# A change to a kernel

A Trainium2 kernel in raw Bass. Each change is traced through the code before it is run; then its result is given, and at the end why.

## The inputs

From the reference program:

~~~python
D_MODEL = 1024
BATCH = 1
SEQ = 1024
DEPTH = 2
N_META = 16
HEAD_DIM = 64
N_Q_HEADS = 16
N_KV_HEADS = 4
Q_PER_KV = N_Q_HEADS // N_KV_HEADS
D_ATTN = N_Q_HEADS * HEAD_DIM
D_KV = N_KV_HEADS * HEAD_DIM
WINDOW = 128
BLOCK = 128
ROPE_THETA = 10000.0
ATTN_SCALE = HEAD_DIM ** -0.5
NEG_INF = -1e30
D_SSM = D_MODEL // 2
SSM_GROUP = 16
N_SSM_GROUPS = D_SSM // SSM_GROUP
SSM_STATE = 64
DT_MIN = 1e-3
DT_MAX = 1e-1
D_FF = 4 * D_MODEL
RMS_EPS = 1e-6
D_IN = D_SSM + D_ATTN + 2 * D_KV + 2 * D_MODEL
kernel_name = "hybrid_s5_swa_sink_gated_block"
_drawn_inputs = setup_inputs
def setup_inputs(seed: int = 0) -> dict:
    key = jax.random.key(seed)
    ks = jax.random.split(key, 24)
    f32 = jnp.float32
    def nrm(k, shape, std):
        return std * jax.random.normal(k, shape, f32)
    G, N, C = N_SSM_GROUPS, SSM_STATE, SSM_GROUP
    a_im_init = math.pi * jnp.arange(N, dtype=f32)[None, None, :]
    return {
        "x": nrm(ks[0], (BATCH, SEQ, D_MODEL), 1.0),
        "meta_tokens": nrm(ks[1], (N_META, D_MODEL), 1.0),
        "norm_mix_pre": 1.0 + nrm(ks[2], (DEPTH, D_MODEL), 0.02),
        "norm_mix_post": 1.0 + nrm(ks[3], (DEPTH, D_MODEL), 0.02),
        "norm_mlp_pre": 1.0 + nrm(ks[4], (DEPTH, D_MODEL), 0.02),
        "norm_mlp_post": 1.0 + nrm(ks[5], (DEPTH, D_MODEL), 0.02),
        "w_in": nrm(ks[6], (DEPTH, D_MODEL, D_IN), D_MODEL ** -0.5),
        "ssm_a_re": -0.5 + nrm(ks[7], (DEPTH, G, N), 0.01),
        "ssm_a_im": a_im_init + nrm(ks[8], (DEPTH, G, N), 0.01),
        "ssm_log_dt": jax.random.uniform(ks[9], (DEPTH, G), f32, math.log(DT_MIN), math.log(DT_MAX)),
        "ssm_b_re": nrm(ks[10], (DEPTH, G, N, C), (2.0 * C) ** -0.5),
        "ssm_b_im": nrm(ks[11], (DEPTH, G, N, C), (2.0 * C) ** -0.5),
        "ssm_c_re": nrm(ks[12], (DEPTH, G, C, N), 0.5),
        "ssm_c_im": nrm(ks[13], (DEPTH, G, C, N), 0.5),
        "ssm_d": nrm(ks[14], (DEPTH, G, C), 1.0),
        "w_glu": nrm(ks[15], (DEPTH, D_SSM, D_SSM), D_SSM ** -0.5),
        "b_glu": nrm(ks[16], (DEPTH, D_SSM), 0.01),
        "attn_sinks": nrm(ks[17], (DEPTH, N_Q_HEADS), 0.5),
        "w_o_ssm": nrm(ks[18], (DEPTH, D_SSM, D_MODEL), D_SSM ** -0.5),
        "w_o_attn": nrm(ks[19], (DEPTH, D_ATTN, D_MODEL), D_ATTN ** -0.5),
        "w_out": nrm(ks[20], (DEPTH, D_MODEL, D_MODEL), D_MODEL ** -0.5),
        "w_up": nrm(ks[21], (DEPTH, D_MODEL, D_FF), D_MODEL ** -0.5),
        "w_down": nrm(ks[22], (DEPTH, D_FF, D_MODEL), D_FF ** -0.5),
    }
def setup_inputs(seed=0):
    import zlib
    import numpy as np
    out = dict(_drawn_inputs(seed))
    spreads = {}
    factors = {'norm_mix_post': 3.07,
     'norm_mlp_pre': 8.975,
     'norm_mlp_post': 9.74,
     'ssm_a_re': 64.0,
     'b_glu': 8.0,
     'attn_sinks': 8.0}
    for name, (base, spread) in spreads.items():
        noise = np.random.default_rng([zlib.crc32(name.encode()), seed]).standard_normal(out[name].shape)
        drawn = base * np.exp(spread * noise) if base else spread * noise
        out[name] = __import__('jax').numpy.asarray(drawn.astype(out[name].dtype))
    for name, factor in factors.items():
        out[name] = (out[name] * factor).astype(out[name].dtype)
    return out
~~~

## The kernel

This version passes the check below. Parts that the changes do not touch are left out, as marked.

~~~python
from contextlib import ExitStack
import numpy as np
import concourse.bass as bass
from concourse import mybir
P = 128
D = 1024
SEQ = 1024
NMETA = 16
DEPTH = 2
KD = D // P
L = SEQ + NMETA
NC3 = 3
CW = 348
LP = NC3 * CW
# ... lines 15 to 27 left out
DFF = 4 * D
EPS = 1e-6
SCALE = HD ** -0.5
KEYS = 288
KOFF = 144
NEG = -1e30
# ... lines 34 to 40 stand in the diff
ALU = mybir.AluOpType
ACT = mybir.ActivationFunctionType
AX = mybir.AxisListType
ds = bass.ds
def a_use(s):
    if s < 16:
        return 1 + s // 2 if s % 2 == 0 else None
    if s < 32:
# ... lines 49 to 63 stand in the diff
        base = (nc.sbuf_base + 31) // 32 * 32
        def at(name, shape, off, dt=F32):
# ... lines 66 to 71 stand in the diff
        WHI, WLO = at("w_hi", [P, 2, KD, P], 5 * TL + 2048, F32R), at("w_lo", [P, 2, KD, P], 5 * TL + 4096, F32R)
        M0 = 5 * TL + 6144
        ident = at("ident", [P, P], M0)
        ones = at("ones", [P, P], M0 + 128)
        gains = at("gains", [P, DEPTH, 4, KD], M0 + 256)
# ... lines 77 to 82 left out
        MT = at("m_tiles", [P, 4, LP], M1)
# ... lines 84 to 113 left out
        nv, ny, nt, rstd = (at(f"n_{k}", [P, LP], 2 * TL + i * LP) for i, k in enumerate(("v", "y", "t", "rstd")))
        sqr = at("sq_ring", [P, 2, LP], 2 * TL + 4 * LP)
        nx = at("n_x", [P, 2, LP], 2 * TL + 6 * LP)
# ... lines 117 to 130 left out
        PA = ctx.enter_context(nc.psum_tensor("ps_a", [P, 3, 512], F32))
        PB = ctx.enter_context(nc.psum_tensor("ps_b", [P, 3, 512], F32))
# ... lines 133 to 139 left out
        xd = dram("x_spill", (KD, P, LP))
# ... lines 141 to 143 left out
        def sem(name):
            return ctx.enter_context(nc.semaphore(name))
# ... lines 146 to 150 left out
        strip_done = sem("strip_done")
        free_a = sem("free_a")
        free_b = sem("free_b")
        init_tr = sem("init_tr")
        x_ready = sem("x_ready")
        sq_ready = sem("sq_ready")
        sq_used = sem("sq_used")
        stat_done = sem("stat_done")
        var_done = sem("var_done")
        rs0_done = sem("rs0_done")
        hx_ready = sem("hx_ready")
        hx_hi = sem("hx_hi")
# ... lines 163 to 169 stand in the diff
        u_stored = [sem("u_stored0"), sem("u_stored1")]
        rot_ready = sem("rot_ready")
        rope_done = sem("rope_done")
        pool_init = sem("pool_init")
        v_ready = sem("v_ready")
# ... lines 175 to 214 left out
        hid_ready = sem("hid_ready")
        relu_done = sem("relu_done")
        acc_done = sem("acc_done")
        passed = sem("passed")
# ... lines 219 to 232 left out
        def v3(t):
            return t.rearrange("p (c w) -> p c w", c=NC3)
        def pset(s):
            return PA if a_use(s) is not None else PB
        @block.sync
        def _(sp):
# ... lines 239 to 242 left out
            for l in range(DEPTH):
                for i in range(4):
                    sp.dma_start(gains[:, l, i, :], norms[i][l].rearrange("(k p) -> p k", p=P), allow_slow_non_contiguous=True).then_inc(const_loaded, 16)
# ... lines 246 to 249 left out
            sp.dma_start(WRAW[:, 0, :, :], W["w_in"][0:D, 0:P].rearrange("(k p) c -> p k c", p=P)).then_inc(w_loaded[0], 16)
            with sp.Fori(0, DEPTH) as l:
                S = l * STRIPS
                def strip(s, par, rows, row0, col0, ks):
                    sp.wait_ge(w_split, s + 1)
                    sp.sem_inc(passed, 1)
# ... lines 256 to 258 left out
                def tables():
                    sp.wait_ge(h_ready, l * 16 + 8)
# ... lines 261 to 279 left out
                sp.wait_ge(x_stored, 16 * (KD + 16 * l))
                for k in range(2):
                    sp.wait_ge(u_stored[k], 16 * (2 * l + 2) + 16)
                sp.sem_inc(passed, 1)
                coef_loads(l * NB)
                def attention_loads(i, last=False):
# ... lines 286 to 289 left out
                    sp.sem_inc(passed, 1)
# ... lines 291 to 295 left out
                    sp.sem_inc(passed, 1)
                    for t in range(CT):
                        sp.dma_start(Mtoe[CG * t:CG * t + CG, :, CG * t:P], Gs[0:CG, :, 0:P - CG * t]).then_inc(toe_loaded, 16)
                    if not last:
# ... lines 300 to 302 left out
                attention_loads(NB - 1, last=True)
                with sp.Fori(0, 4) as i:
                    for par in range(2):
                        strip(S + S_OA + 2 * i + par, par, W["w_oa"], l * D, (2 * i + par) * P, KD)
                with sp.Fori(0, 2) as i:
                    for par in range(2):
                        strip(S + S_GLU + 2 * i + par, par, W["w_glu"], l * 512, (2 * i + par) * P, 4)
# ... lines 310 to 319 stand in the diff
                                  q * D + (2 * i + par) * P, KD)
                    with sp.Fori(0, 4) as i:
# ... lines 322 to 327 stand in the diff
            pe.sem_inc(strip_done, 2)
            pe.sem_inc(sq_used, 2)
            pe.sem_inc(tr_done, 1)
            pe.wait_ge(const_loaded, 16 * 14)
            pe.wait_ge(xtok_loaded, 16 * (NBLK + 1))
            for k in range(KD):
                ps, fr = (PA, free_a) if k % 2 == 0 else (PB, free_b)
                pe.wait_ge(fr, k // 2 + 1)
                for n in range(NBLK):
# ... lines 337 to 352 stand in the diff
                    for c in range(NC3):
                        mm = pe.matmul(PA[:, c, 0:CW], ones[:, :], MT[:, 0, c * CW:(c + 1) * CW], start=True, stop=True)
                    mm.then_inc(stat_done, 1)
                def ksteps(ps, par, ks, rh, rl, k0, total, waits=None):
                    for k in ks:
                        if waits:
                            waits(k)
                        for t, (w, r) in enumerate(((WHI, rh), (WHI, rl), (WLO, rh))):
                            for c in range(NC3):
                                mm = pe.matmul(ps[:, c, 0:CW], w[:, par, k, :], r[:, k0 + k, c * CW:(c + 1) * CW],
                                               start=(k == 0 and t == 0), stop=(k == total - 1 and t == 2))
                    return mm
                def take(s_static, s, i2):
                    pe.wait_ge(w_split, S + s + 3)
                    if a_use(s_static) is not None:
                        pe.wait_ge(free_a, A + a_use(s_static) + i2 + 1)
                    else:
                        pe.wait_ge(free_b, B + b_use(s_static) + i2 + 1)
                def strips(s0, n, total, rh, rl, extra=0, waits=None):
                    with pe.Fori(0, n // 2) as i:
# ... lines 373 to 379 stand in the diff
                    ps = pset(S_V + par)
                    for n in range(NBLK + 1):
                        t0 = NMETA + n * P if n < NBLK else 0
                        dst = ps[:, n // 4, (n % 4) * P:(n % 4 + 1) * P]
                        for k in range(KD):
                            for t, (w, r) in enumerate(((WHI, HH), (WHI, HL), (WLO, HH))):
                                mm = pe.matmul(dst, r[:, k, t0:t0 + P], w[:, par, k, :],
                                               start=(k == 0 and t == 0), stop=(k == KD - 1 and t == 2))
                    mm.then_inc(strip_done, 1)
                pe.wait_ge(stage_qk, l * 9 + 1)
                pe.wait_ge(free_b, B + 8 + 1)
                pe.sem_inc(passed, 1)
# ... lines 392 to 397 left out
                pe.sem_inc(passed, 1)
# ... lines 399 to 404 left out
                pe.sem_inc(passed, 1)
# ... lines 406 to 440 left out
                def banks_free(un):
# ... lines 442 to 444 left out
                    pe.sem_inc(passed, 1)
# ... lines 446 to 476 left out
                def s5_c(b):
                    pe.wait_ge(s5_scan, b + 1)
                    pe.wait_ge(toe_loaded, 128 * (b + 1))
                    pe.sem_inc(passed, 1)
# ... lines 481 to 489 left out
                pe.sem_inc(passed, 1)
                def attention(i, first=False):
                    b = l * NB + i
                    for u8 in range(8):
# ... lines 494 to 499 left out
                        gi = u8 // 2
                        if u8 % 2 == 0:
                            pe.wait_ge(w_split, S + S_G + gi + 4 * i + 3)
                            pe.wait_ge(free_a, A + 9 + gi + 4 * i + 1)
                            ksteps(PA, gi % 2, range(0, 4), HH, HL, 0, KD)
                        else:
                            ksteps(PA, gi % 2, range(4, 8), HH, HL, 0, KD).then_inc(strip_done, 1)
# ... lines 507 to 515 left out
                        if not (first and u8 == 0):
                            pv(un - 1, (kv - 1) % NKV)
                        transposes(un, ev.get(u8) if u8 else None)
                attention(0, first=True)
# ... lines 520 to 524 left out
                pe.wait_ge(y_out, l * 32 + 33)
                pe.sem_inc(passed, 1)
                strips(S_OA, 8, KD, HH, HL, waits=lambda k: pe.wait_ge(ys_ready, l * KD + k + 1))
                zl = BL[:, 4:8, :]
                strips(S_GLU, 4, 4, BL, zl, waits=lambda k: pe.wait_ge(z_ready, l * 4 + k + 1))
# ... lines 530 to 543 stand in the diff
                ps, fr, u0 = (PA, free_a, A) if n % 2 == 0 else (PB, free_b, B)
                pe.wait_ge(fr, u0 + n // 2 + 1)
                for k in range(KD):
                    mm = pe.transpose(ps[:, k // 4, (k % 4) * P:(k % 4 + 1) * P],
                                      X[:, k, NMETA + n * P:NMETA + (n + 1) * P], ident[:, :])
                mm.then_inc(out_tr, 1)
        @block.scalar
        def _(act):
            for k in range(2):
                act.sem_inc(u_stored[k], 16)
            act.sem_inc(g_stored, 16)
            def w_high(s, par):
                s2 = s[1]
                act.wait_ge(w_loaded[par], 16 * (s2 + 1))
                act.wait_ge(strip_done, s[0] + 1)
                act.activation(WHI[:, par, :, :], WRAW[:, par, :, :], ACT.Copy).then_inc(w_hi, 1)
            w_high((0, 0), 0)
            act.wait_ge(const_loaded, 16 * 14)
            act.activation(bgluh[:, :, :], bglu[:, :, :], ACT.Copy, scale=0.5)
            act.wait_ge(pool_init, 1)
            for k in range(KD):
                ps, fr = (PA, free_a) if k % 2 == 0 else (PB, free_b)
                act.wait_ge(init_tr, k + 1)
                act.activation(X[:, k, NMETA:L].rearrange("p (c w) -> p c w", c=2), ps[:, 0:2, :], ACT.Copy)
                act.activation(X[:, k, 0:NMETA], ps[:, 2, 0:NMETA], ACT.Copy).then_inc(fr, 1)
# ... lines 569 to 574 stand in the diff
                def nxt(s, i):
# ... lines 576 to 609 stand in the diff
                        act.wait_ge(strip_done, S + S_U + par + 2 * i + 3)
                        act.activation(v3(ut[:, :]), pset(par)[:, :, 0:CW], ACT.Copy).then_inc(freed(par), 1)
                        act.drain()
                        act.wait_ge(u_stored[par], 16 * (2 * l + i) + 16)
                        act.activation(ust[:, par, :, :], ut[:, 0:L].rearrange("p (j t) -> p t j", t=CT),
                                       ACT.Copy).then_inc(u_copied, 1)
# ... lines 616 to 621 left out
                act.activation(T2p[:, 16:32], T1p[:, 112:128], ACT.Sin, scale=-1.0, bias=float(np.pi / 2)).then_inc(s5_e[1], 1)
                with act.Fori(0, 5) as i:
                    for par in range(2):
                        nxt(S_Q + par, i)
                        act.wait_ge(strip_done, S + S_Q + par + 2 * i + 3)
                        act.wait_ge(rope_done, l * 10 + 2 * i + par + 1)
                        for qd in range(4):
                            o, r = 32 * qd, 32 * (qd ^ 1)
                            act.activation(v3(rot[o:o + 32, :]), pset(par)[r:r + 32, :, 0:CW], ACT.Copy).then_inc(rot_ready, 1)
                act.wait_ge(pool_init, l * 5 + 6)
                for par in range(2):
                    nxt(S_V + par, 0)
                    act.wait_ge(strip_done, S + S_V + par + 3)
                    ps = pset(par)
# ... lines 636 to 639 left out
                    mm.then_inc(freed(par), 1)
# ... lines 641 to 658 left out
                act.activation(pt_sb[0:NMETA, 0, 0:2, :], PT[0][0:NMETA, 0:256].rearrange("p (a b) -> p a b", a=2),
                               ACT.Copy).then_inc(m0_done[5], 1)
# ... lines 661 to 673 left out
                def attention(i, first=False, last=False):
                    b = l * NB + i
                    for u8 in range(8):
# ... lines 677 to 686 left out
                        gi = u8 // 2
# ... lines 688 to 695 left out
                        if u8 == 0:
                            act.wait_ge(s5_pe, 3 * b + 1)
                            for ri in range(2):
                                for g2 in range(2):
                                    src = PS[0][NS * g2:NS * g2 + NS, ri * P:(ri + 1) * P].rearrange(
                                        "q (p g c) -> q p g c", p=4, g=2)[:, :, g2, :]
                                    mm = act.activation(Cc[NS * g2:NS * g2 + NS, :, ri, :], src, ACT.Copy,
                                                        scale=1.0 - 2.0 * ri)
# ... lines 704 to 706 left out
                        elif u8 == 3:
# ... lines 708 to 711 left out
                            act.activation(Min[:, :, :, :].rearrange("q p r w -> q (p r w)").rearrange("q (c w) -> q c w", c=2),
                                           PB[:, 0:2, :], ACT.Copy).then_inc(s5_ev, 1)
# ... lines 714 to 733 left out
                act.wait_ge(strip_done, S + 31 + 3)
                act.wait_ge(y_out, l * 32 + 33)
                act.sem_inc(passed, 1)
                with act.Fori(0, KD) as k:
                    act.activation(HH[:, ds(k, 1), :], QY[:, ds(k, 1), :], ACT.Copy).then_inc(ys_hi, 1)
                with act.Fori(0, 4) as i:
# ... lines 740 to 742 left out
                    act.activation(MT[:, 2, 0:L].rearrange("p (j t) -> p j t", t=CT),
                                   X[:, ds(i, 1), 0:L].rearrange("p o (t j) -> p (o j) t", t=CT), ACT.Square).then_inc(ge[0], 1)
                    act.wait_ge(ge[2], l * 4 + i + 1)
                    act.activation(MT[:, 3, 0:L], MT[:, 2, 0:L], ACT.Tanh, scale=0.7978845608028654).then_inc(ge[3], 1)
                    act.wait_ge(ev_f, l * EVF + i + 1)
                    act.activation(BL[:, ds(i, 1), :], X[:, ds(4 + i, 1), :], ACT.Copy, scale=0.5).then_inc(ev_hi, 1)
                with act.Fori(0, 2) as i:
                    for par in range(2):
                        nxt(S_GLU + par, i)
                        act.wait_ge(strip_done, S + S_GLU + par + 2 * i + 3)
                        act.activation(v3(MT[:, 2, :]), pset(par)[:, :, 0:CW], ACT.Tanh, scale=0.5,
                                       bias=bgluh[:, ds(l, 1), ds(2 * i + par, 1)].rearrange("p a b -> p (a b)")
                                       ).then_inc(freed(par), 1)
                        act.wait_ge(ev_f, l * EVF + 4 + 2 * i + par + 1)
                        act.activation(XR[:, ds(2 * i + par, 1), :], MT[:, 3:4, :], ACT.Copy, scale=0.25).then_inc(ev_hi, 1)
                with act.Fori(0, 4) as i:
                    for par in range(2):
                        nxt(S_OS + par, i)
                        act.wait_ge(ev_f, l * EVF + 8 + 2 * i + par + 1)
                        act.activation(BH[:, ds(2 * i + par, 1), :], MT[:, 3:4, :], ACT.Copy, scale=0.5).then_inc(ev_hi, 1)
                act.wait_ge(mg_ready, l * KD + KD)
                act.sem_inc(passed, 1)
                with act.Fori(0, 4) as i:
                    for par in range(2):
                        nxt(S_OUT + par, i)
                        act.wait_ge(strip_done, S + S_OUT + par + 2 * i + 3)
                        act.wait_ge(mix_acc, l * 16 + 2 * i + par + 1)
# ... lines 770 to 789 stand in the diff
                            act.activation(BH[:, ds(2 * i + par, 1), :], MT[:, 3:4, :], ACT.Copy).then_inc(ev_hi, 1)
                    with act.Fori(0, 4) as i:
                        for par in range(2):
                            nxt(S_FF + 8 + par, i + 8 * q)
                            if last:
                                t = 2 * i + par
                                if par == 0:
                                    act.wait_ge(free_a, A + a_use(S_FF + 8) + 8 * q + i + 2)
                                else:
                                    act.wait_ge(free_b, B + b_use(S_FF + 9) + 8 * q + i + 2)
                                act.wait_ge(mix_acc, l * 16 + 8 + t + 1)
                                act.activation(MT[:, 1:2, :], X[:, ds(t, 1), :], ACT.Square).then_inc(mix_sq, 1)
# ... lines 802 to 815 stand in the diff
                    act.wait_ge(out_stored[n % 2], 16 * (n // 2))
                ps, fr, u0 = (PA, free_a, DEPTH * A_PER + A_INIT) if n % 2 == 0 else (PB, free_b, DEPTH * B_PER + B_INIT)
                act.activation(OT[:, n % 2, :].rearrange("p (c w) -> p c w", c=2), ps[:, 0:2, :], ACT.Copy).then_inc(fr, 1)
                act.wait_ge(fr, u0 + n // 2 + 2)
                act.dma_start(out[n * P:(n + 1) * P, :], OT[:, n % 2, :]).then_inc(out_stored[n % 2], 16)
            for k in range(2):
                act.wait_ge(out_stored[k], 16 * (NBLK // 2))
            act.wait_ge(x_stored, 16 * (KD + 16 * DEPTH))
            act.wait_ge(g_stored, 16 * (16 * DEPTH) + 16)
            act.wait_ge(y_stored, 128 * NB * DEPTH + 128)
            for k in range(2):
                act.wait_ge(u_stored[k], 16 * 2 * DEPTH + 16)
        @block.vector
        def _(dve):
# ... lines 830 to 836 stand in the diff
            dve.sem_inc(hid_ready, 1)
            dve.sem_inc(pv_done, 1)
            def w_low(s, par):
                dve.wait_ge(w_hi, s + 1)
                dve.tensor_tensor(WLO[:, par, :, :], WRAW[:, par, :, :], WHI[:, par, :, :].bitcast(F32),
                                  ALU.subtract).then_inc(w_split, 1)
            def split_low(lo, src, hi, scale, done):
                dve.scalar_tensor_tensor(out=lo, in0=src, scalar=scale, in1=hi.bitcast(F32), op0=ALU.mult,
                                         op1=ALU.subtract).then_inc(done, 1)
            w_low(0, 0)
            dve.wait_ge(const_loaded, 16 * 14)
            with dve.Fori(0, DEPTH) as l:
                S = l * STRIPS
# ... lines 850 to 888 stand in the diff
                dve.wait_ge(tab_loaded, 64 * (l + 1))
                dve.sem_inc(passed, 1)
                def rope(par, i, s0, tile, dst):
                    w_low(S + s0 + par + 1 + 2 * i, (par + 1) % 2)
                    dve.drain()
                    dve.wait_ge(rot_ready, 4 * (l * 10 + tile + 1))
                    dve.tensor_tensor(v3(rt1[:, :]), pset(par)[:, :, 0:CW], v3(cosb[:, :]), ALU.mult).then_inc(freed(par), 1)
                    dve.tensor_tensor(rt2[:, :], rot[:, :], sinb[:, :], ALU.mult)
                    dve.drain()
                    for o, c0, c1 in dst:
                        mm = dve.tensor_tensor(o, rt1[:, c0:c1], rt2[:, c0:c1], ALU.add)
                    mm.then_inc(rope_done, 1)
                with dve.Fori(0, 4) as i:
                    for par in range(2):
                        rope(par, i, S_Q, 2 * i + par, [(QY[:, ds(2 * i + par, 1), :].rearrange("p o w -> p (o w)"), 0, LP)])
                dve.wait_ge(x_stored, 16 * (KD + 16 * l))
# ... lines 905 to 937 left out
                def attention(i, first=False):
                    for u8 in range(8):
# ... lines 940 to 943 left out
                        for g in range(4):
                            dve.wait_ge(scores_done, 4 * un + g + 1)
                            dve.scalar_tensor_tensor(out=s_sb[:, g, :], in0=PS[g % 2][:, 0:KEYS], scalar=SCALE,
                                                     in1=mask[:, :], op0=ALU.mult, op1=ALU.add).then_inc(stt_done, 1)
# ... lines 948 to 955 left out
                        if u8 % 2 == 1:
                            gi = u8 // 2
# ... lines 958 to 982 left out
                with dve.Fori(0, 4) as i:
                    for par in range(2):
                        w_low(S + S_OA + par + 1 + 2 * i, (par + 1) % 2)
                        t = 2 * i + par
                        dve.wait_ge(strip_done, S + S_OA + t + 3)
                        dve.wait_ge(gate_loaded[par], 16 * (l * 8 + i + 1))
                        dve.scalar_tensor_tensor(out=QY[:, ds(t, 1), :].rearrange("p o (c w) -> p (o c) w", c=NC3),
                                                 in0=v3(MT[:, par, :]), scalar=1.0, in1=pset(par)[:, :, 0:CW],
                                                 op0=ALU.add, op1=ALU.mult).then_inc(freed(par), 1)
# ... lines 992 to 998 left out
                    dve.tensor_tensor(tk(MT[:, 2, 0:L]), tk(MT[:, 2, 0:L]), yr, ALU.mult).then_inc(ge[2], 1)
                    dve.wait_ge(ge[3], l * 4 + i + 1)
                    dve.scalar_tensor_tensor(out=xz, in0=tk(MT[:, 3, 0:L]), scalar=1.0, in1=yr,
                                             op0=ALU.add, op1=ALU.mult).then_inc(ev_f, 1)
                    dve.wait_ge(ev_hi, l * EVH + i + 1)
                    split_low(BL[:, ds(4 + i, 1), :], X[:, ds(4 + i, 1), :], BL[:, ds(i, 1), :], 0.5, z_ready)
                with dve.Fori(0, 2) as i:
                    for par in range(2):
# ... lines 1007 to 1009 left out
                        if par == 0:
                            dve.wait_ge(free_a, A + a_use(S_GLU) + i + 2)
                        else:
                            dve.wait_ge(free_b, B + b_use(S_GLU + 1) + i + 2)
                        dve.scalar_tensor_tensor(out=MT[:, 3:4, :], in0=MT[:, 2:3, :], scalar=1.0, in1=X[:, ds(4 + k, 1), :],
                                                 op0=ALU.add, op1=ALU.mult).then_inc(ev_f, 1)
                        dve.wait_ge(ev_hi, l * EVH + 4 + k + 1)
                        split_low(XR[:, ds(4 + k, 1), :], MT[:, 3:4, :], XR[:, ds(k, 1), :], 0.25, z2_ready)
                with dve.Fori(0, 4) as i:
                    for par in range(2):
                        t = 2 * i + par
                        w_low(S + S_OS + par + 1 + 2 * i, (par + 1) % 2)
                        dve.wait_ge(strip_done, S + S_OS + t + 3)
                        dve.wait_ge(gate_loaded[par], 16 * (l * 8 + 4 + i + 1))
                        dve.scalar_tensor_tensor(out=v3(MT[:, 2, :]), in0=v3(MT[:, par, :]), scalar=1.0,
                                                 in1=pset(par)[:, :, 0:CW], op0=ALU.add, op1=ALU.mult).then_inc(freed(par), 1)
                        dve.drain()
                        dve.tensor_tensor(MT[:, 3:4, :], MT[:, 2:3, :], QY[:, ds(t, 1), :], ALU.add).then_inc(ev_f, 1)
                        dve.wait_ge(ev_hi, l * EVH + 8 + t + 1)
                        split_low(BL[:, ds(t, 1), :], MT[:, 3:4, :], BH[:, ds(t, 1), :], 0.5, mg_ready)
# ... lines 1030 to 1042 stand in the diff
                    dve.sem_inc(passed, 1)
                    with dve.Fori(0, 4) as i:
                        for par in range(2):
                            t = 2 * i + par
                            w_low(S + S_FF + 8 + par + 1 + 2 * i + 16 * q, (par + 1) % 2)
                            dve.wait_ge(strip_done, S + S_FF + 8 + t + 16 * q + 3)
                            xt = X[:, ds(t, 1), :].rearrange("p o (c w) -> p (o c) w", c=NC3)
                            dve.tensor_tensor(xt, xt, pset(par)[:, :, 0:CW], ALU.add).then_inc(freed(par), 1)
                post_norm(1, 3, 3)
        @block.gpsimd
        def _(pool):
            def await_(s, v):
# ... lines 1055 to 1060 stand in the diff
            pool.drain()
            pool.sem_inc(pool_init, 1)
            def tt(o, a, b, op):
                return pool.tensor_tensor(o, a, b, op)
            def cmul(o, x, re_b, im_b, t1, t2, op=ALU.subtract):
                tt(t1, x, re_b, ALU.mult)
                tt(t2, x, im_b, ALU.mult)
                pool.drain()
                return tt(o, t1, t2[:, :, ::-1] if len(t2.shape) == 3 else t2[:, :, ::-1, :], op)
            with pool.Fori(0, DEPTH) as l:
                await_(h_ready, l * 16 + 8)
                await_(x_stored, 16 * (KD + 16 * l))
# ... lines 1073 to 1084 left out
                await_(s5_coef, 64 * (l + 1))
# ... lines 1086 to 1106 left out
                pool.sem_inc(s5_e[0], 1)
                await_(s5_e[1], l + 1)
# ... lines 1109 to 1193 left out
                def batch(i):
# ... lines 1195 to 1202 left out
                    pool.sem_inc(s5_w, 1)
                    await_(s5_ev, 3 * b + 2)
# ... lines 1205 to 1208 left out
                    tt(Gs[0:CG, :, 0:CG], Gs[0:CG, :, 0:CG], tg, ALU.add).then_inc(s5_g, 1)
                    pool.drain()
                    await_(s5_ev, 3 * b + 3)
# ... lines 1212 to 1235 left out
                    pool.sem_inc(s5_scan, 1)
                input_matrices(0)
                with pool.Fori(0, NB - 1) as i:
                    batch(i)
                    await_(toe_loaded, 128 * (l * NB + i + 1))
                    input_matrices(i + 1)
                batch(NB - 1)
                await_(y_stored, 128 * NB * (l + 1) + 128)
                await_(y_out, l * 32 + 33)
                for k in range(4):
                    pool.dma_start(X[:, k, 0:L], yd[k * P:(k + 1) * P, :, :].rearrange("c t j -> c (t j)")).then_inc(yr_loaded, 16)
                await_(g_stored, 16 * 16 * (l + 1) + 16)
                def gate(t, par):
                    pool.dma_start(MT[:, par:par + 1, :], gd[ds(t, 1), :, :].rearrange("o p w -> p o w")).then_inc(gate_loaded[par], 16)
                A, B = l * A_PER + A_INIT, l * B_PER + B_INIT
                for par in range(2):
                    gate(8 + par, par)
                with pool.Fori(1, 4) as i:
                    for par in range(2):
                        await_(free_a if par == 0 else free_b,
                                     (A + a_use(S_OA) if par == 0 else B + b_use(S_OA + 1)) + i + 1)
                        gate(8 + 2 * i + par, par)
                for par in range(2):
                    await_(free_a if par == 0 else free_b,
                                 (A + a_use(S_OA) if par == 0 else B + b_use(S_OA + 1)) + 4 + 1)
                    gate(par, par)
                with pool.Fori(1, 4) as i:
                    for par in range(2):
                        await_(free_a if par == 0 else free_b,
                                     (A + a_use(S_OS) if par == 0 else B + b_use(S_OS + 1)) + i + 1)
                        gate(2 * i + par, par)
                await_(mg_ready, l * KD + KD)
# ... lines 1268 to 1281 stand in the diff
def shape_constants():
    inv = (1.0 / (10000.0 ** (np.arange(0, HD, 2, dtype=np.float32) / HD))).astype(np.float32)
    ang = np.arange(L, dtype=np.float32)[None, :] * inv[:, None]
    cos, sin = np.zeros((P, LP), np.float32), np.zeros((P, LP), np.float32)
    cos[:, :L] = np.tile(np.cos(ang), (4, 1))
# ... lines 1287 to 1314 left out
~~~

## The check

Each version is built for the chip and then run in the instruction-level simulator with its race detector on. The run must end, and the outputs must be finite and agree with the reference within bounds. A version can fail by a data race, a semaphore race, a deadlock, NaN or inf, wrong values, a read of memory that it has not written, or a refusal by the build. The simulator fills memory that was never written with NaN and refuses most reads of bytes that still belong to an earlier tile.

## Change 1, to the kernel above

~~~diff
--- before.py
+++ after.py
@@ -34,7 +34,7 @@
 S_U, S_Q, S_K, S_V, S_G = 0, 4, 12, 14, 16
 S_OA, S_GLU, S_OS, S_OUT, S_FF = 32, 40, 44, 52, 60
 STRIPS = 124
-A_PER, B_PER = 74, 54
+A_PER, B_PER = 73, 55
 A_INIT, B_INIT = 4, 4
 F32 = mybir.dt.float32
 F32R = mybir.dt.float32r
@@ -49,15 +49,15 @@
         return 9 + s - 16
     if s < 60:
         return 25 + (s - 32) // 2 if s % 2 == 0 else None
-    return 41 + (s - 60) // 2 if s % 2 == 0 else None
+    return 40 + (s - 60) // 2 if s % 2 == 0 else None
 def b_use(s):
     if s < 16:
         return (s - 1) // 2
     if s < 60:
         return 8 + (s - 33) // 2
-    return 22 + (s - 61) // 2
+    return 23 + (s - 61) // 2
 EVF, EVH = 16, 48
-A_PRE1, A_POST1, A_PRE2, A_POST2 = 0, 39, 40, 73
+A_PRE1, A_POST1, B_PRE2, A_POST2 = 0, 39, 22, 72
 def build(nc, x, meta, norms, w_in, a_re, a_im, log_dt, b_re, b_im, c_re, c_im, d_skip, w_glu, b_glu, sinks,
           w_o_ssm, w_o_attn, w_out, w_up, w_down, cos_t, sin_t, mask_t, mask0_t, ident_t, out):
     with ExitStack() as ctx:
@@ -66,6 +66,7 @@
             return nc.alloc_sbuf_tensor_at(name, shape, dt, offset=base + 4 * off, align_bytes=4)
         TL = KD * LP
         HH, HL = at("h_hi", [P, KD, LP], 0, F32R), at("h_lo", [P, KD, LP], TL, F32R)
+        XO = at("x_old", [P, KD, LP], TL)
         BH, BL = at("b_hi", [P, KD, LP], 2 * TL, F32R), at("b_lo", [P, KD, LP], 3 * TL, F32R)
         X, XR = at("x_res", [P, KD, LP], 4 * TL), at("z2_split", [P, KD, LP], 4 * TL, F32R)
         WRAW = at("w_raw", [P, 2, KD, P], 5 * TL)
@@ -163,7 +164,8 @@
         h_ready = sem("h_ready")
         mix_sq = sem("mix_sq")
         mix_acc = sem("mix_acc")
-        xo_loaded = [sem("xo_loaded0"), sem("xo_loaded1")]
+        xo_loaded = sem("xo_loaded")
+        post_scaled = sem("post_scaled")
         x_stored = sem("x_stored")
         tab_loaded = sem("tab_loaded")
         u_copied = sem("u_copied")
@@ -310,10 +312,16 @@
                 with sp.Fori(0, 4) as i:
                     for par in range(2):
                         strip(S + S_OS + 2 * i + par, par, W["w_os"], l * 512, (2 * i + par) * P, 4)
+                def x_old(t, strips_done, j):
+                    sp.wait_ge(strip_done, S + strips_done + 2)
+                    sp.wait_ge(x_stored, 16 * ((1 + j) * KD + 16 * l))
+                    sp.sem_inc(passed, 1)
+                    sp.dma_start(XO[:, ds(t, 1), :], xd[ds(t, 1), :, :].rearrange("o p w -> p o w")).then_inc(xo_loaded, 16)
                 with sp.Fori(0, 4) as i:
                     for par in range(2):
                         strip(S + S_OUT + 2 * i + par, par, W["w_out"], l * D, (2 * i + par) * P, KD)
-                with sp.Fori(0, 4) as q:
+                        x_old(2 * i + par, S_OA + 8, 0)
+                def mlp_loads(q, last=False):
                     with sp.Fori(0, 4) as i:
                         for par in range(2):
                             strip(S + S_FF + 16 * q + 2 * i + par, par, W["w_up"], l * D,
@@ -322,6 +330,11 @@
                         for par in range(2):
                             strip(S + S_FF + 16 * q + 8 + 2 * i + par, par, W["w_down"], l * DFF + q * D,
                                   (2 * i + par) * P, KD)
+                            if last:
+                                x_old(2 * i + par, S_FF + 56, 1)
+                with sp.Fori(0, 3) as q:
+                    mlp_loads(q)
+                mlp_loads(3, last=True)
                 strip(S + STRIPS, 0, W["w_in"], (1 - l) * D, 0, KD)
         @block.tensor
         def _(pe):
@@ -337,16 +350,17 @@
                     pe.transpose(ps[:, n // 4, (n % 4) * P:(n % 4 + 1) * P], XT[:, n + 1, k * P:(k + 1) * P], ident[:, :])
                 pe.transpose(ps[:, 2, 0:NMETA], XT[0:NMETA, 0, k * P:(k + 1) * P],
                              ident[0:NMETA, 0:NMETA]).then_inc(init_tr, 1)
+            def pre_stats(q0):
+                for k in range(KD):
+                    pe.wait_ge(sq_ready, q0 + k + 1)
+                    for c in range(NC3):
+                        mm = pe.matmul(PA[:, c, 0:CW], ones[:, :], sqr[:, k % 2, c * CW:(c + 1) * CW],
+                                       start=(k == 0), stop=(k == KD - 1))
+                    mm.then_inc(sq_used, 1)
+            pe.wait_ge(free_a, A_INIT + 1)
+            pre_stats(0)
             with pe.Fori(0, DEPTH) as l:
                 S, A, B = l * STRIPS, l * A_PER + A_INIT, l * B_PER + B_INIT
-                def pre_stats(a, q0):
-                    pe.wait_ge(free_a, A + a + 1)
-                    for k in range(KD):
-                        pe.wait_ge(sq_ready, l * 16 + q0 + k + 1)
-                        for c in range(NC3):
-                            mm = pe.matmul(PA[:, c, 0:CW], ones[:, :], sqr[:, k % 2, c * CW:(c + 1) * CW],
-                                           start=(k == 0), stop=(k == KD - 1))
-                        mm.then_inc(sq_used, 1)
                 def post_stats(a, n):
                     pe.wait_ge(free_a, A + a + 1)
                     pe.wait_ge(mix_acc, l * 16 + n + 1)
@@ -373,7 +387,6 @@
                         for par in range(2):
                             take(s0 + par, extra * 16 + s0 + 2 * i + par, i + extra * 8)
                             ksteps(pset(s0 + par), par, range(total), rh, rl, 0, total, waits).then_inc(strip_done, 1)
-                pre_stats(A_PRE1, 0)
                 strips(S_U, 14, KD, HH, HL, waits=lambda k: pe.wait_ge(h_ready, l * 16 + k + 1))
                 for par in range(2):
                     take(S_V + par, S_V + par, 0)
@@ -530,14 +543,33 @@
                 strips(S_OS, 8, 4, XR, XR[:, 4:8, :], waits=lambda k: pe.wait_ge(z2_ready, l * 4 + k + 1))
                 strips(S_OUT, 8, KD, BH, BL, waits=lambda k: pe.wait_ge(mg_ready, l * KD + k + 1))
                 post_stats(A_POST1, 8)
-                pre_stats(A_PRE2, 8)
-                def quarter(q):
-                    strips(S_FF, 8, KD, HH, HL, extra=q, waits=lambda k: pe.wait_ge(h_ready, l * 16 + 8 + k + 1))
+                take(S_FF, S_FF, 0)
+                pe.wait_ge(free_b, B + B_PRE2 + 1)
+                for k in range(KD):
+                    pe.wait_ge(h_ready, l * 16 + 8 + k + 1)
+                    mm = ksteps(PA, 0, [k], HH, HL, 0, KD)
+                    if k == KD - 1:
+                        mm.then_inc(strip_done, 1)
+                    pe.wait_ge(sq_ready, l * 16 + 8 + k + 1)
+                    for c in range(NC3):
+                        mm = pe.matmul(PB[:, c, 0:CW], ones[:, :], sqr[:, k % 2, c * CW:(c + 1) * CW],
+                                       start=(k == 0), stop=(k == KD - 1))
+                    mm.then_inc(sq_used, 1)
+                def quarter(q, first=False):
+                    if first:
+                        take(S_FF + 1, S_FF + 1, 0)
+                        ksteps(PB, 1, range(KD), HH, HL, 0, KD).then_inc(strip_done, 1)
+                        strips(S_FF + 2, 6, KD, HH, HL)
+                    else:
+                        strips(S_FF, 8, KD, HH, HL, extra=q)
                     strips(S_FF + 8, 8, KD, BH, BL, extra=q,
                            waits=lambda k: pe.wait_ge(hid_ready, l * 32 + q * 8 + k + 2))
-                with pe.Fori(0, 4) as q:
+                quarter(0, first=True)
+                with pe.Fori(1, 4) as q:
                     quarter(q)
                 post_stats(A_POST2, 16)
+                pe.wait_ge(free_a, A + A_PER + 1)
+                pre_stats(l * 16 + 16)
             A, B = DEPTH * A_PER + A_INIT, DEPTH * B_PER + B_INIT
             pe.wait_ge(x_ready, 16 * DEPTH + 1)
             for n in range(NBLK):
@@ -569,6 +601,11 @@
                 act.wait_ge(fr, k // 2 + 2)
                 act.drain()
                 act.dma_start(xd[k], X[:, k, :]).then_inc(x_stored, 16)
+            def square(k, q0):
+                act.wait_ge(sq_used, q0 + k + 1)
+                act.activation(sqr[:, k % 2, :], X[:, k, :], ACT.Square).then_inc(sq_ready, 1)
+            for k in range(KD):
+                square(k, 0)
             with act.Fori(0, DEPTH) as l:
                 S, S2 = l * STRIPS, l * (STRIPS // 2)
                 A, B = l * A_PER + A_INIT, l * B_PER + B_INIT
@@ -576,34 +613,15 @@
                     w_high((S + s + 1 + 2 * i, S2 + (s + 1) // 2 + i), (s + 1) % 2)
                 def freed(s):
                     return free_a if a_use(s) is not None else free_b
-                def squares(q0):
-                    for k in range(KD):
-                        if q0 == 0:
-                            act.wait_ge(x_ready, l * 16 + 1)
-                        else:
-                            act.wait_ge(x_ready, l * 16 + k + 2)
-                        act.wait_ge(sq_used, l * 16 + q0 + k + 1)
-                        act.activation(sqr[:, k % 2, :], X[:, k, :], ACT.Square).then_inc(sq_ready, 1)
-                        if q0 == 8:
-                            store_x(k)
-                def store_x(k):
-                    act.dma_start(xd[k], X[:, k, :]).then_inc(x_stored, 16)
-                    if k + 2 < KD:
-                        old_x(k + 2)
-                def old_x(k):
-                    act.dma_start(MT[:, 2 + k % 2, :], xd[k]).then_inc(xo_loaded[k % 2], 16)
-                def rsqrt0(a):
-                    act.wait_ge(free_a, A + a + 2)
+                def rsqrt0(freed, n):
+                    act.wait_ge(freed, n + 2)
                     act.activation(ny[:, :], nv[:, :], ACT.Ln)
                     act.drain()
                     act.activation(ny[:, :], ny[:, :], ACT.Exp, scale=-0.5).then_inc(rs0_done, 1)
-                def h_high(q0):
-                    for k in range(KD):
-                        act.wait_ge(hx_ready, l * 16 + q0 + k + 1)
-                        act.activation(HH[:, k, :], nx[:, k % 2, :], ACT.Copy).then_inc(hx_hi, 1)
-                squares(0)
-                rsqrt0(A_PRE1)
-                h_high(0)
+                rsqrt0(free_a, A + A_PRE1)
+                for k in range(KD):
+                    act.wait_ge(hx_ready, l * 8 + k + 1)
+                    act.activation(HH[:, k, :], nx[:, k % 2, :], ACT.Copy).then_inc(hx_hi, 1)
                 with act.Fori(0, 2) as i:
                     for par in range(2):
                         nxt(S_U + par, i)
@@ -770,20 +788,19 @@
                         act.activation(v3(MT[:, 1, :]), pset(par)[:, :, 0:CW], ACT.Square).then_inc(mix_sq, 1)
                         act.activation(X[:, ds(2 * i + par, 1), :].rearrange("p o (c w) -> p (o c) w", c=NC3),
                                        pset(par)[:, :, 0:CW], ACT.Copy).then_inc(freed(par), 1)
-                act.wait_ge(x_stored, 16 * (KD + 16 * l))
-                for k in range(2):
-                    old_x(k)
-                rsqrt0(A_POST1)
-                squares(8)
-                rsqrt0(A_PRE2)
-                h_high(8)
+                rsqrt0(free_a, A + A_POST1)
+                for k in range(KD):
+                    act.wait_ge(x_ready, l * 16 + k + 2)
+                    act.activation(HH[:, k, :], X[:, k, :], ACT.Identity,
+                                   scale=gains[:, ds(l, 1), 2, k:k + 1].rearrange("p a b -> p (a b)")).then_inc(hx_hi, 1)
+                    square(k, l * 16 + 8)
+                    act.dma_start(xd[k], X[:, k, :]).then_inc(x_stored, 16)
+                rsqrt0(free_b, B + B_PRE2)
                 def mlp(q, last):
                     with act.Fori(0, 4) as i:
                         for par in range(2):
                             nxt(S_FF + par, i + 8 * q)
-                            act.wait_ge(strip_done, S + S_FF + par + 2 * i + 16 * q + 3)
-                            act.activation(v3(MT[:, 2, :]), pset(par)[:, :, 0:CW], ACT.Relu).then_inc(freed(par), 1)
-                            act.drain()
+                            act.wait_ge(relu_done, l * 32 + q * 8 + 2 * i + par + 1)
                             act.wait_ge(hid_ready, l * 32 + q * 8 + 2 * i + par + 1)
                             act.activation(MT[:, 3, :], MT[:, 2, :], ACT.Square)
                             act.drain()
@@ -802,14 +819,11 @@
                 with act.Fori(0, 3) as q:
                     mlp(q, False)
                 mlp(3, True)
-                act.wait_ge(x_stored, 16 * (2 * KD + 16 * l))
-                act.wait_ge(hid_ready, l * 32 + 33)
-                for k in range(2):
-                    old_x(k)
-                rsqrt0(A_POST2)
+                rsqrt0(free_a, A + A_POST2)
                 for k in range(KD):
                     act.wait_ge(x_ready, l * 16 + 8 + k + 2)
-                    store_x(k)
+                    square(k, l * 16 + 16)
+                    act.dma_start(xd[k], X[:, k, :]).then_inc(x_stored, 16)
             for n in range(NBLK):
                 act.wait_ge(out_tr, n + 1)
                 if n >= 2:
@@ -830,7 +844,6 @@
             dve.sem_inc(w_split, 2)
             dve.sem_inc(free_a, 1)
             dve.sem_inc(free_b, 1)
-            dve.sem_inc(x_ready, 1)
             dve.sem_inc(rope_done, 1)
             dve.sem_inc(stt_done, 2)
             dve.sem_inc(y_out, 1)
@@ -850,39 +863,40 @@
                 A, B = l * A_PER + A_INIT, l * B_PER + B_INIT
                 def freed(s):
                     return free_a if a_use(s) is not None else free_b
-                def rsqrt(r):
-                    dve.tensor_scalar(v3(nv[:, :]), PA[:, :, 0:CW], 1.0 / D, EPS, ALU.mult, ALU.add).then_inc(free_a, 1)
+                def rsqrt(ps, freed, r, rstd):
+                    dve.tensor_scalar(v3(nv[:, :]), ps[:, :, 0:CW], 1.0 / D, EPS, ALU.mult, ALU.add).then_inc(freed, 1)
                     dve.wait_ge(rs0_done, l * 4 + r + 1)
                     dve.scalar_tensor_tensor(out=nt[:, :], in0=nv[:, :], scalar=-0.5, in1=ny[:, :], op0=ALU.mult, op1=ALU.mult)
                     dve.drain()
                     dve.tensor_tensor(nt[:, :], nt[:, :], ny[:, :], ALU.mult)
                     dve.drain()
-                    dve.scalar_tensor_tensor(out=rstd[:, :], in0=nt[:, :], scalar=1.5, in1=ny[:, :], op0=ALU.add, op1=ALU.mult)
+                    dve.scalar_tensor_tensor(out=rstd, in0=nt[:, :], scalar=1.5, in1=ny[:, :], op0=ALU.add, op1=ALU.mult)
                     dve.drain()
                 def gain(i, k):
                     return gains[:, ds(l, 1), i, k:k + 1].rearrange("p a b -> p (a b)")
-                def pre_norm(q0, gi, r):
-                    dve.wait_ge(sq_used, l * 16 + q0 + KD + 2)
-                    rsqrt(r)
-                    for k in range(KD + 1):
-                        if k > 1:
-                            dve.drain()
+                def post_norm(j, gi, r, pre=None):
+                    dve.wait_ge(stat_done, l * 2 + j + 1)
+                    rsqrt(PA, free_a, r, rstd[:, :])
+                    lag = 3
+                    for k in range(KD + (lag if pre is not None else 0)):
                         if k < KD:
-                            dve.scalar_tensor_tensor(out=nx[:, k % 2, :], in0=X[:, k, :], scalar=gain(gi, k), in1=rstd[:, :],
-                                                     op0=ALU.mult, op1=ALU.mult).then_inc(hx_ready, 1)
-                        if k > 0:
-                            dve.wait_ge(hx_hi, l * 16 + q0 + k)
-                            split_low(HL[:, k - 1, :], nx[:, (k - 1) % 2, :], HH[:, k - 1, :], 1.0, h_ready)
-                def post_norm(j, gi, r):
-                    dve.wait_ge(stat_done, l * 2 + j + 1)
-                    rsqrt(r)
-                    for k in range(KD):
-                        dve.scalar_tensor_tensor(out=nx[:, k % 2, :], in0=X[:, k, :], scalar=gain(gi, k), in1=rstd[:, :],
-                                                 op0=ALU.mult, op1=ALU.mult)
+                            dve.scalar_tensor_tensor(out=X[:, k, :], in0=X[:, k, :], scalar=gain(gi, k), in1=rstd[:, :],
+                                                     op0=ALU.mult, op1=ALU.mult).then_inc(post_scaled, 1)
+                        if pre is not None and k >= lag:
+                            t = k - lag
+                            dve.wait_ge(hx_hi, l * 16 + 8 + t + 1)
+                            split_low(HL[:, t, :], X[:, t, :], HH[:, t, :], gain(pre, t), h_ready)
+                dve.wait_ge(sq_used, l * 16 + KD + 2)
+                rsqrt(PA, free_a, 0, rstd[:, :])
+                for k in range(KD + 1):
+                    if k > 1:
                         dve.drain()
-                        dve.wait_ge(xo_loaded[k % 2], 16 * (l * 8 + j * 4 + k // 2 + 1))
-                        dve.tensor_tensor(X[:, k, :], nx[:, k % 2, :], MT[:, 2 + k % 2, :], ALU.add).then_inc(x_ready, 1)
-                pre_norm(0, 0, 0)
+                    if k < KD:
+                        dve.scalar_tensor_tensor(out=nx[:, k % 2, :], in0=X[:, k, :], scalar=gain(0, k), in1=rstd[:, :],
+                                                 op0=ALU.mult, op1=ALU.mult).then_inc(hx_ready, 1)
+                    if k > 0:
+                        dve.wait_ge(hx_hi, l * 16 + k)
+                        split_low(HL[:, k - 1, :], nx[:, (k - 1) % 2, :], HH[:, k - 1, :], 1.0, h_ready)
                 with dve.Fori(0, 2) as i:
                     for par in range(2):
                         w_low(S + S_U + par + 1 + 2 * i, (par + 1) % 2)
@@ -1030,13 +1044,19 @@
                 with dve.Fori(0, 4) as i:
                     for par in range(2):
                         w_low(S + S_OUT + par + 1 + 2 * i, (par + 1) % 2)
-                post_norm(0, 1, 1)
-                pre_norm(8, 2, 2)
+                post_norm(0, 1, 1, pre=2)
+                dve.wait_ge(sq_used, l * 16 + 8 + KD + 2)
+                rsqrt(PB, free_b, 2, MT[:, 0, :])
                 with dve.Fori(0, 4) as q:
                     with dve.Fori(0, 4) as i:
                         for par in range(2):
                             t = 2 * i + par
                             w_low(S + S_FF + par + 1 + 2 * i + 16 * q, (par + 1) % 2)
+                            dve.wait_ge(strip_done, S + S_FF + t + 16 * q + 3)
+                            dve.scalar_tensor_tensor(out=v3(MT[:, 2, :]), in0=pset(par)[:, :, 0:CW], scalar=0.0,
+                                                     in1=v3(MT[:, 0, :]), op0=ALU.max, op1=ALU.mult).then_inc(relu_done, 1)
+                            dve.drain()
+                            dve.sem_inc(freed(par), 1)
                             dve.wait_ge(ev_hi, l * EVH + 16 + q * 8 + t + 1)
                             split_low(BL[:, ds(t, 1), :], MT[:, 3:4, :], BH[:, ds(t, 1), :], 1.0, hid_ready)
                     dve.wait_ge(acc_done, l + 1)
@@ -1055,6 +1075,7 @@
                 pool.wait_ge(s, v)
                 pool.sem_inc(passed, 1)
             pool.sem_inc(mix_acc, 1)
+            pool.sem_inc(x_ready, 1)
             pool.sem_inc(y_stored, 128)
             pool.memset(ones[:, :], 1.0)
             pool.memset(X[:, :, L:LP], 0.0)
@@ -1268,14 +1289,20 @@
                 for j in range(2):
                     if j == 1:
                         await_(h_ready, l * 16 + 16)
+                        await_(sq_ready, l * 16 + 16)
                         await_(x_stored, 16 * (2 * KD + 16 * l))
                         pool.memset(X[:, :, :], 0.0).then_inc(acc_done, 1)
+                        await_(relu_done, l * 32 + 32)
                     pool.memset(MT[:, 0, :], 0.0)
                     pool.drain()
                     with pool.Fori(0, KD) as t:
                         await_(mix_sq, l * 16 + 8 * j + t + 1)
                         tt(MT[:, 0, :], MT[:, 0, :], MT[:, 1, :], ALU.add).then_inc(mix_acc, 1)
                         pool.drain()
+                    for k in range(KD):
+                        await_(xo_loaded, 16 * (l * 16 + j * 8 + k + 1))
+                        await_(post_scaled, l * 16 + j * 8 + k + 1)
+                        tt(X[:, k, :], X[:, k, :], XO[:, k, :], ALU.add).then_inc(x_ready, 1)
 _INS = ["x", "meta_tokens", "norm_mix_pre", "norm_mix_post", "norm_mlp_pre", "norm_mlp_post", "w_in", "ssm_a_re",
         "ssm_a_im", "ssm_log_dt", "ssm_b_re", "ssm_b_im", "ssm_c_re", "ssm_c_im", "ssm_d", "w_glu", "b_glu",
         "attn_sinks", "w_o_ssm", "w_o_attn", "w_out", "w_up", "w_down"]
~~~

### Trace

1. Hunks in order.
 - Constants: A_PER 73, B_PER 55; the second pre-norm statistic moves from a PA use to PB use 22.
 - `XO` is new at offset TL, the bytes of HL.
 - `xo_loaded` goes from two semaphores to one; `post_scaled` is new.
 - SP: `x_old` loads xd into XO during the S_OUT strips and the last w_down strips.
 - PE: `pre_stats` moves before the layer loop and to each layer's end; FF strip 0 is interleaved with statistics in PB.
 - ACT: `square` is moved, HH is written as X times gain, and Relu is removed.
 - DVE: `post_norm` scales X in place and splits with lag 3; Relu and the rstd multiply read MT[:, 0].
 - Pool: the initial `x_ready` increment, new waits, and the residual adds.

2. Bank counts. A uses: 0, strips 1..8, 9..24, 25..38, POST1 39, FF 40 to 40+62//2=71, POST2 72, so 73. B uses: 0..7, 8..21, PRE2 22, FF 23 to 23+62//2=54, so 55. `rsqrt0(free_b, B + B_PRE2)` waits for B+24, which is met after the increment in `rsqrt(PB, free_b, ...)`. These close.

3. Statistics ring. `square(k, q0)` waits for sq_used at q0+k+1, with two initial increments, so the use of square k-2 is complete. Bases are 0, 16l+8 and 16l+16: the layer-1 DVE wait is 16+8+2=26, which is 2+8+8+8. Before the loop, PE waits for free_a 5, met by one initial and four ACT increments. The extra group after layer 1 writes PA without a release; the output transposes follow it on PE, whose PSUM writes land in issue order according to the Trainium skill's PSUM page. It closes.

4. Does the interleaved FF strip deadlock? PE at k needs h_ready 16l+8+k+1. DVE splits t=k after hx_hi t, which ACT raises after x_ready, which Pool raises after post_scaled. DVE scales chunks 0..3 before its first hx_hi wait. ACT's square k needs only the statistics of k-2. `take(S_FF, ...)` needs w_low(S+60), traced in the S_OUT loop at i=3, par=1. For strip 61, w_high and w_low come after rsqrt0 and rsqrt, and the statistics need neither. No cycle.

5. HL and XO share bytes. The j=0 load waits for strip_done S+42, so all S_OA reads of HL are over; S_GLU, S_OS and S_OUT read other tiles. DVE writes HL[:, t] after hx_hi t, hence after Pool's read of XO[:, t]. The j=1 load waits for S+118, which covers strip 115, the last w_up strip. In the next layer the DVE sq_used wait covers all eight x_ready increments. The reuse is ordered, provided that Pool's wait proves that each XO chunk landed.

6. MT and the FF arithmetic. rstd in MT[:, 0] is written after stat_done and read by 32 relu operations; Pool clears it after relu_done 32l+32. MT[:, 2] is rewritten only after ev_hi of the previous strip, which follows ACT's Square. The DVE operation has PSUM as in0 and SBUF as in1, one PSUM input, which is legal. Since rstd is positive, relu(h)*rstd equals the normalised result. `dve.drain()` precedes `sem_inc(freed(par), 1)`, so the release follows completion. BH overlays nv to nx: sqr in BH[4:6] has been read before the first relu, because DVE waits for sq_used. It closes.

7. X itself. Pool clears X after h_ready, sq_ready and x_stored, which cover the split, the square and the spill. DVE's FF adds wait for acc_done. In the final layer x_ready reaches 1+32=33, which is PE's wait. It closes.

8. The single load semaphore. SP issues eight DMAs per phase, each `.then_inc(xo_loaded, 16)`. Pool waits `await_(xo_loaded, 16 * (l * 16 + j * 8 + k + 1))`: 16 for chunk 0, 32 for chunk 1, 64 for chunk 3, 128 for chunk 7. Can the next DMA be in flight before the earlier one is complete? Between x_old(0) and x_old(1) SP runs `strip`, with `sp.wait_ge(w_split, s + 1)`, then waits for strip_done and x_stored. The w_split count at s=53 proves only that w_low(S+51) is done. None of these waits names xo_loaded, and no printed chain from a load's completion reaches SP during the phase: Pool's first xo_loaded wait comes after all eight mix_sq, when later loads may already be out.

9. Is there an order between those DMAs? The Trainium skill's DMA page says that a DMA runs on up to 16 SDMA engines that finish independently, that completion is not FIFO per issuing engine, and that two in-flight DMAs sharing one semaphore can satisfy the earlier one's threshold by the later one's increments. So 16 can be made of 12 increments of load 0 and 4 of load 1, and Pool would add XO[:, 0] with rows missing. Chunk 7's count of 128 is the only sound threshold in phase j=0.

10. Does another wait repair it? `await_(post_scaled, ...)` orders DVE's scaling of X. The h_ready and sq_ready waits of j=1 stand before its loads' use and say nothing about them. The removed code had `xo_loaded[k % 2]` and issued old_x(k+2) only after x_ready k, so one load was open per semaphore. Printed w_loaded, gate_loaded and out_stored also have one per slot. x_stored is waited on at whole-group totals, and is unaffected.

11. Consequences. The same ambiguous wait is all that orders XO's write before Pool's read, DVE's HL write after the load, and ACT's rewrite of xd[k] after SP's read. A data race could therefore be named too, but its root is the semaphore threshold, first met at chunk 0 of layer 0.

12. Forecast: counts, banks, tile reuse and arithmetic hold up. The fault found is that partial waits on xo_loaded can be met by different DMAs' increments, which a race detector can find whatever the timing. A semaphore race is expected. What remains in favour of a pass is a detector that treats the loads of one queue as completing in order.

Verdict before the run: it fails with a semaphore race (chance of passing: 22 in 100).

### Result

The version passed the check.

## Why change 1 passed

A near version failed with a data race:

~~~text
RaceCondition: Single-core race (core 0)
WRITE(x_res_54) without proper synchronization with prior op READ(x_res_54) which is Activation instruction #745, but this WRITE is only synchronized with Activation instructions through #744.
Prior Instruction I-6823 : ACT Activation wait:S[sq_used]>=R[Activation_tmp_6820] out=[dt.float32@sq_ring_102_set+1044:[[2088, 128], [1, 1044]]] in=[dt.float32@x_res_54_set+7308:[[8352, 128], [1, 1044]], 0, 1, 0] func=ActivationFunctionType.Square  update:S[sq_ready]++1
Current Instruction I-10319 :  PL Memset out=[dt.float32@x_res_54_set:[[8352, 128], [1, 8352]]] mode=Const constant=0  update:S[acc_done]++1
~~~

From that version to this one:

~~~diff
--- before.py
+++ after.py
@@ -1290,4 +1290,5 @@
                     if j == 1:
                         await_(h_ready, l * 16 + 16)
+                        await_(sq_ready, l * 16 + 16)
                         await_(x_stored, 16 * (2 * KD + 16 * l))
                         pool.memset(X[:, :, :], 0.0).then_inc(acc_done, 1)
~~~

The easiest place to break is Pool's `pool.memset(X[:, :, :], 0.0)`, which erases the residual while ACT may still be squaring it. `square(k, l * 16 + 8)` is issued after the HH activation of the same chunk. `h_ready` reaches back, through DVE's `hx_hi` wait, only to that HH activation. `x_stored` counts DMAs that ACT starts without waiting for its Square.

`await_(sq_ready, l * 16 + 16)` closes this: 8 squares before the loop plus 8 here make 16 at l=0, and 8+8+8+8=32 at l=1.

Without that line, the near version's message names a Square reading offset 7308 = 7 × 1044, the last chunk, as `Activation instruction #745`, with the memset ordered only through `#744`, likely chunk 7's HH activation. That reading comes from the message and the code.

The shared `xo_loaded` also holds. Pool first waits on it after all eight `mix_sq`, hence after strip 59 (later 123). That strip's weights were loaded on SP after chunks 0 to 6. The Trainium skill's DMA page says an engine's semaphore write lands after all its earlier writes; both loads appear to span 128 partitions, so 16 engines. Chunk 7 needs the full count. No run shows which ordering the checker credited.

On a chip. No chip run of this version is shown, and a pass in the simulator leaves that open.

The trace in hindsight. Steps 8, 9 and 11 are wrong. Step 8 claimed "no printed chain from a load's completion reaches SP during the phase" and stopped there, though the read that needs the ordering is on Pool. It noted that Pool's wait follows all eight `mix_sq`, then drew the opposite conclusion.

The chain can be followed, though the DMA inside `strip` stands in lines left out: `strip(S + S_OUT + 2 * i + par, ...)` precedes each `x_old`, so strip 59's load is issued after `x_old` 0 to 6. `w_high` waits for its `w_loaded`, then `w_split`, `strip_done` and the eighth `mix_sq` follow. Strip 123 does the same for j=1. Step 11's "all that orders" fails with it: this chain also orders chunks 0 to 6, and chunk 7's full count is not ambiguous. Step 9 used the page's mixing example, which assumes the earlier load may still be open at the wait; it did not apply the page's rule on strongly ordered semaphore writes.

Step 10 said the `sq_ready` wait says nothing about the loads, which is true, and step 7 gave its right purpose, but without testing what `h_ready` and `x_stored` leave uncovered. Step 12's semaphore race therefore does not follow.

To carry over. When several loads share a semaphore, check what the consumer has already waited for: a later load's full completion on the same 16 engines may prove the earlier ones landed. Before a buffer is cleared, match each of its readers to a wait that proves that reader finished, since a DMA issued after an activation does not show the activation finished.
